# Bidirectional delta-rule recurrence block with convolution branch, gating and output projection

A Trainium2 kernel in Tile, and a series of changes to it. Each change is traced through the code, then its result is given.

Phase 1 normalises and modulates the input, projects it with F32R high and low parts, and spills per-chunk operands to DRAM. Phase 2 walks 17 stages of two direction groups with eight units each: `partM` forms masked products on the PE, `partI` inverts small triangular blocks on GpSimd through DRAM, `partW`, `partU` and `partB` build the `g.E` tiles, and `partS` steps the recurrent state. The strings `ORDER` and `ORDER_END` set where the generators of the next stage, and the rest of this stage's `partB`, advance among the eight steps of `partS`. Phase 3 multiplies by the output weights and applies the last gates and norm. Tile draws every semaphore and gives each tagged tile its slot at its first write.

## The inputs

The reference program's inputs, by name, type and shape:

~~~text
x_prompt: float32 [1, 128, 1024]
x_sample: float32 [1, 2048, 1024]
c: float32 [1, 1024]
state_wkv: float32 [1, 1, 2, 8, 64, 64]
c_ctx: float32 [1024]
w_ada: float32 [1, 1024, 3072]
b_ada: float32 [1, 3072]
norm_g: float32 [1, 1024]
w_in: float32 [1, 1024, 4096]
shift_mu: float32 [1, 3, 512]
decay_w0: float32 [1, 2, 512]
decay_down: float32 [1, 2, 1024, 64]
decay_up: float32 [1, 2, 64, 512]
iclr_bias: float32 [1, 2, 512]
iclr_down: float32 [1, 2, 1024, 64]
iclr_up: float32 [1, 2, 64, 512]
kk_scale: float32 [1, 512]
ka_scale: float32 [1, 512]
bonus_rk: float32 [1, 512]
gn_w: float32 [1, 512]
gn_b: float32 [1, 512]
conv_w: float32 [1, 3, 512]
w_out: float32 [1, 1024, 1024]
final_g: float32 [1024]
~~~

## The kernel

This version passes the check below. Parts that the changes do not touch are left out, as marked.

~~~python
import numpy as np
from contextlib import ExitStack
import concourse.bass as bass
from concourse import mybir
from concourse.masks import make_identity
F32 = mybir.dt.float32
F32R = mybir.dt.float32r
BF16 = mybir.dt.bfloat16
AF = mybir.ActivationFunctionType
ALU = mybir.AluOpType
PSUM = bass.MemoryType.PSUM
DRAM = bass.MemoryType.DRAM
NT = 2176
NCTX = 128
BLK = [(0, 384), (384, 384), (768, 384), (1152, 384), (1536, 384), (1920, 256)]
THIRD = [(0, 1), (2, 3), (4, 5)]
DEC = 0.6065306597126334
V_MU, V_W0, V_IB, V_KK, V_KA, V_RK, V_GW, V_GB, V_CW, V_NG, V_BSH, V_BSC, V_C, V_CC = (
    0, 12, 20, 28, 32, 36, 40, 44, 48, 60, 68, 76, 84, 92)
NV = 100
D_MU1, D_MUH, D_W0H, D_IBH, D_KA2, D_RKQ, D_GWH, D_GBH, D_CWH = 0, 12, 24, 32, 40, 44, 48, 52, 56
ND = 68
OPS = dict(al0=0, rh0=1, ka0=2, be0=3, be1=0, ka1=1, rh1=2, al1=3)
class Ctx:
    pass
class Pool:
    def __init__(self, K, name, side, bufs=1, space=None):
        kw = dict(space=space) if space else {}
        self.cm = K.tc.tile_pool(name=name, bufs=bufs, side=side, reuse_waits="tile", **kw)
        self.tile = self.cm.__enter__().tile
    def close(self):
        self.cm.__exit__(None, None, None)
def phase1(K):
    nc, tc, A, S = K.nc, K.tc, K.A, K.S
    V, G, P, T = nc.vector, nc.gpsimd, nc.scalar, nc.tensor
# ... lines 36 to 44 left out
    idt = cp.tile([128, 128], F32, name="idt")
    make_identity(nc, idt)
    vec = cp.tile([128, NV], F32, name="vec")
    nc.sync.dma_start(vec[:], A["vec"])
    ones = tp.tile([128, 128], F32, tag="pv", name="ones", bufs=1)
    nc.sync.dma_start(ones[:], A["cst"][:, 0:128])
    onr = cp.tile([128, 128], F32R, name="onr")
    V.tensor_copy(onr[:], ones[:])
    onf = cp.tile([128, 128], F32R, name="onf")
    V.tensor_scalar(onf[:], ones[:], 0.0, 1.0, ALU.mult, ALU.add)
    smask = ca.tile([128, 384], BF16, name="smask")
    eps = cp.tile([128, 1], F32, name="eps")
    V.memset(eps[:], 1e-6)
    nln2 = cp.tile([128, 1], F32, name="nln2")
    V.memset(nln2[:], -0.6931471805599453)
    dv = cp.tile([128, ND], F32, name="dv")
    def ts(o, i, s1, s2=None, o0=ALU.mult, o1=ALU.add, eng=V):
        if s2 is None:
            eng.tensor_scalar(o, i, s1, None, o0)
        else:
            eng.tensor_scalar(o, i, s1, s2, o0, o1)
# ... lines 66 to 73 left out
    def vcol(i):
        return vec[:, i:i + 1]
    def dcol(i):
        return dv[:, i:i + 1]
    def load_up():
        raw = ta_.tile([128, 2, 2, 512], F32, tag="x", name="upraw", bufs=1)
        for h in range(2):
            nc.sync.dma_start(raw[h * 64:h * 64 + 64], A["wup"].rearrange("n (d p) c -> p n d c", d=2))
        parts = ca.tile([128, 8, 512], F32R, tag="upx", name="ups")
        hi, lo = [parts[:, i:i + 4].rearrange("p (n d) c -> p n d c", d=2) for i in (0, 4)]
        for n in range(2):
            V.tensor_copy(hi[:, n], raw[:, n])
            V.tensor_tensor(lo[:, n], raw[:, n], hi[:, n].bitcast(F32), ALU.subtract)
            for d in range(2):
                up[n, d] = (hi[:, n, d], lo[:, n, d])
    kept = set()
    def load_w(cb):
        w = wp.tile([128, 2, 8, 128], F32R, tag="w", name=f"w{cb}_{K.u()}", bufs=4)
        if cb in kept:
            nc.sync.dma_start(w[:].bitcast(F32), S["wsp"][cb])
            return w
        raw = wp.tile([128, 8, 128], F32, tag="wr", name=f"wr{cb}_{K.u()}", bufs=2)
        nc.sync.dma_start(raw[:], A["win"][cb])
        P.copy(w[:, 0], raw[:])
        V.tensor_tensor(w[:, 1], raw[:], w[:, 0].bitcast(F32), ALU.subtract)
        nc.sync.dma_start(S["wsp"][cb], w[:].bitcast(F32))
        kept.add(cb)
        return w
    def run(gen):
        for _ in gen:
            pass
    def make_h(j, x):
        t0, n = BLK[j]
        xt, rt = x
        hh = (hr if j in (0, 3) else hl).tile([128, 2, 8, 384], F32R, tag="h", name=f"h{j}")
        hs[j] = hh
        segs = [(0, 128, 1), (128, n, 0)] if j == 0 else [(0, n, 0)]
        for k in range(8):
            if k and k % 2 == 0:
                yield k
            gs, sh = gsh[k // 4]
            for a, b, s in segs:
                c = slice(a, b)
                V.scalar_tensor_tensor(xt[:, k, c], xt[:, k, c], gs[:, k % 4, s:s + 1], rt[:, c], ALU.mult, ALU.mult)
                P.activation(hh[:, 0, k, c], xt[:, k, c], AF.Identity, bias=sh[:, k % 4, s:s + 1])
                V.scalar_tensor_tensor(hh[:, 1, k, c], xt[:, k, c], sh[:, k % 4, s:s + 1], hh[:, 0, k, c].bitcast(F32), ALU.add, ALU.subtract)
        yield 8
    def dense(w, hh, n, nm):
        ps = pmm.tile([128, 384], F32, tag="mm", name=f"mm{nm}_{K.u()}")
        products(ps, w, hh, n, range(8))
        return ps
    def products(ps, w, hh, n, ks):
        for k in ks:
            T.matmul(ps[:, :n], w[:, 0, k], hh[:, 0, k, :n], start=k == 0, stop=False)
            T.matmul(ps[:, :n], w[:, 0, k], hh[:, 1, k, :n], start=False, stop=False)
            T.matmul(ps[:, :n], w[:, 1, k], hh[:, 0, k, :n], start=False, stop=k == 7)
    sc = cp.tile([128, 8, 2], F32, name="silu_c")
    th = tp.tile([128, 8, 2], F32, tag="silth", name="silth")
# ... lines 132 to 136 left out
    def load_x(j, pool=ta_, tag="x"):
        t0, n = BLK[j]
        xt = pool.tile([128, 8, 384], F32, tag=tag, name=f"x{j}")
        nc.sync.dma_start(xt[:, :, :n], A["xt"].rearrange("(k p) t -> p k t", p=128)[:, :, t0:t0 + n])
        return xt
    scp = cp.tile([128, 8, 32], F32, name="scp")
    G.memset(scp[:], 0.0)
    V.tensor_copy(scp[:, :, 0:2], sc[:])
    sel = cp.tile([128, 2], F32, name="sel")
    nc.sync.dma_start(sel[:], A["cst"][:, 512:514])
    def mod_rows(ps, wt, ks):
        for i, k in enumerate(ks):
            q = 32 * (k % 4)
            T.matmul(ps[q:q + 32, :], scp[:, k, :], wt[:, i, :], start=k < 4, stop=k >= 4)
    def parts_of(t_, n, nm, eng):
        hi = ta_.tile([128, 384], F32R, tag="hsh", name=f"hsh{nm}", bufs=1)
        lo = ta_.tile([128, 384], F32R, tag="vt", name=f"hsl{nm}", bufs=1)
        P.copy(hi[:, :n], t_[:, :n])
        eng.tensor_tensor(lo[:, :n], t_[:, :n], hi[:, :n].bitcast(F32), ALU.subtract)
        return hi, lo
    def part_sum(o, t_, n, nm, eng=G):
        hi, lo = parts_of(t_, n, nm, eng)
        ps = pax.tile([128, 384], F32, tag="ax", name=f"ps{nm}")
        T.matmul(ps[:, :n], o[:], hi[:, :n], start=True, stop=False)
        T.matmul(ps[:, :n], o[:], lo[:, :n], start=False, stop=True)
        return ps
    def norm(*a):
        run(norm_steps(*a))
        return xb[a[0]]
    def norm_steps(j, xt, eng=G):
        t0, n = BLK[j]
        acc = ta_.tile([128, 384], F32, tag="kk" if j == 1 else "nrm", name=f"ssq{j}", bufs=1)
        P.activation(acc[:, :n], xt[:, 0, :n], AF.Square)
        for k in range(1, 8):
            sq = ta_.tile([128, 384], F32, tag="t", name=f"sqx{j}_{k}", bufs=2)
# ... lines 172 to 181 left out
    hsl = [hr.tile([128, 8, 512], F32, tag="h", name="wadas0")]
    hsl += [hl.tile([128, 12, 512], F32, tag="h", name=f"wadas{i}") for i in range(1, 3)]
# ... lines 184 to 187 left out
    def first_products(ws, ks):
        n = BLK[0][1]
        if ks[0] == 0:
            psf.extend(pmm.tile([128, 384], F32, tag="mm", name=f"mmf{i}_{K.u()}") for i in range(len(ws)))
        for ps, w in zip(psf[-len(ws):], ws):
            products(ps, w, hs[0], n, ks)
    psm = {}
    for i, b in enumerate((0, 2, 1, 3)):
        pr = pmm.tile([128, 512], F32, tag="mm", name=f"psrow{b}")
# ... lines 197 to 207 left out
        rows = tp.tile([128, 512], F32, tag="pv", name=f"modrow{b}", bufs=1)
        V.tensor_copy(rows[:], pr[:])
        hf = b % 2
        if hf not in psm:
            psm[hf] = pax.tile([128, 8, 2], F32, tag="ax", name=f"psmod{hf}")
        for cb in range(4):
            T.matmul(psm[hf][:, b // 2 * 4 + cb, :], rows[:, cb * 128:(cb + 1) * 128], sel[:], start=True, stop=True)
        if b >= 2:
            gs = cp.tile([128, 4, 2], F32, name=f"gs{hf}")
            sh = cp.tile([128, 4, 2], F32, name=f"sh{hf}")
# ... lines 218 to 233 left out
    NRAW = 2
    rawl = [cp.tile([128, 6, 66], F32, name=f"rawl{i}") for i in range(NRAW)]
    rawc = [cp.tile([128, 130], F32, name=f"rawc{i}") for i in range(1)]
# ... lines 237 to 242 left out
    NPP = 1
    pp = [[ca.tile([128, 6, 65], F32, name=f"pp{d}_{i}") for i in range(NPP)] for d in range(2)]
# ... lines 245 to 247 left out
    carry = cp.tile([128, 2, 3, 64], F32, name="vcarry")
    cnt = dict(raw=0, rawc=0, pp=0)
    def rot(lst, key):
        i = cnt[key]
        cnt[key] = i + 1
        return lst[i % len(lst)]
    def lat_off(j):
        return 128 if j == 0 else 0
    def shifted(ps, j, mi, g, nm, bufs=2):
        t0, n = BLK[j]
        lo = lat_off(j)
        R = (n - lo) // 64
        rp = rot(rawl, "raw")
        P.copy(rp[:, :R, 1:65], ps[:, lo:n].rearrange("p (r c) -> p r c", c=64))
        q1 = tp.tile([128, 384], F32, tag="q1", name=f"q1{nm}_{K.u()}", bufs=2)
        P.activation(q1[:, :n], ps[:, :n], AF.Identity, scale=dcol(D_MU1 + mi * 4 + g))
        s = tp.tile([128, 384], F32, tag="sh", name=f"sh{nm}_{K.u()}", bufs=2)
# ... lines 265 to 269 left out
        o = ta_.tile([128, 384], F32, tag="or" if nm == "v" else f"o{nm}", name=f"o{nm}_{K.u()}", bufs=bufs)
        V.scalar_tensor_tensor(o[:, :n], s[:, :n], dcol(D_MUH + mi * 4 + g), q1[:, :n], ALU.mult, ALU.add)
        return o
    def spill(name, g, j, t_, nm):
        t0, n = BLK[j]
        dst = S[f"ops{name[2]}"][OPS[name]] if name in OPS else S[name]
        nc.sync.dma_start(dst[g * 128:(g + 1) * 128, t0:t0 + n], t_[:, :n])
    def mixA(g, j, ws, hh, lw, pre):
        t0, n = BLK[j]
        nch = n // 64
        tl = lambda tag, b=1: (tp if tag == "sg" else ta_).tile([128, 384], F32, tag=tag, name=f"{tag}_{g}_{j}_{K.u()}", bufs=b)
# ... lines 281 to 295 left out
        for d in range(2):
            cs = slice(g * 128, g * 128 + 128)
            def lup(which):
                ps = pmm.tile([128, 384], F32, tag="mm", name=f"up{which}_{K.u()}")
                hi, lo = up[which, d]
                x = lw[which * 2 + d]
                T.matmul(ps[:, :n], hi[:, cs], x[:, :n], start=True, stop=False)
                T.matmul(ps[:, :n], lo[:, cs], x[:, :n], start=False, stop=True)
                return ps
# ... lines 305 to 346 left out
    def gateA(g, j, ws, hh, bsum):
        t0, n = BLK[j]
        tl = lambda tag, b=1: (tp if tag == "sg" else ta_).tile([128, 384], F32, tag=tag, name=f"{tag}_{g}_{j}_{K.u()}", bufs=b)
        wv, wg = ws
        vS = shifted(dense(wv, hh, n, "v"), j, 2, g, "v", 1)
        psv = pax.tile([128, 3, 128], F32, tag="ax", name=f"psv{g}_{j}")
        for i in range(n // 128):
            T.transpose(psv[:, i, :], vS[:, i * 128:(i + 1) * 128], idt[:])
        vt = ta_.tile([128, 3, 128], F32, tag="vt", name=f"vt{g}_{j}", bufs=1)
# ... lines 356 to 360 left out
        mn = ta_.tile([128, 3, 2], F32, tag="vmean", name=f"vmean{g}_{j}", bufs=1)
# ... lines 362 to 374 left out
    def convB(g, j, ws, hh):
        t0, n = BLK[j]
        lo = lat_off(j)
        R = (n - lo) // 64
# ... lines 379 to 381 left out
        ct = tp.tile([128, 384], F32, tag="q1", name=f"ct{g}_{j}", bufs=2)
# ... lines 383 to 385 left out
        def taps(o, prev, mid, nxt):
            ts(o, mid, cw[1])
            if prev is not None:
                V.scalar_tensor_tensor(o, prev, cw[0], o, ALU.mult, ALU.add)
            if nxt is not None:
                V.scalar_tensor_tensor(o, nxt, cw[2], o, ALU.mult, ALU.add)
        o = tp.tile([128, 7, 64], F32, tag="ob", name=f"ob{g}_{j}", bufs=2)
# ... lines 393 to 403 left out
        pv = tp.tile([128, 8, 64], F32, tag="pv", name=f"pv{g}_{j}", bufs=1)
# ... lines 405 to 421 left out
    def gateB(g, j, ws, hh, conv):
# ... lines 423 to 425 left out
        R = (n - lo) // 64
# ... lines 427 to 429 left out
        sg = tp.tile([128, 384], F32, tag="sg", name=f"sgb{g}_{j}", bufs=2)
# ... lines 431 to 433 left out
        bsv = tp.tile([128, 7, 64], F32, tag="pv", name=f"bsv{g}_{j}", bufs=1)
# ... lines 435 to 449 left out
    def gate_rows():
        for b in range(2):
            pr = pmm.tile([128, 512], F32, tag="mm", name=f"psgr{b}")
            for k2 in range(4):
                wt = wp.tile([128, 2, 512], F32, tag="wr", name=f"wgate{b}{k2}", bufs=2)
# ... lines 455 to 457 left out
            rows = tp.tile([128, 512], F32, tag="pv", name=f"gaterow{b}", bufs=1)
# ... lines 459 to 461 left out
            pg = pmm.tile([2, 512], F32, tag="mm", name=f"psgate{b}")
            T.matmul(pg[:], sel[:], rows[:], start=True, stop=True)
            gr = tp.tile([2, 512], F32, tag="pv", name=f"gate{b}", bufs=1)
# ... lines 465 to 468 left out
    def lora_down(j, wd, wi, pre):
        n = BLK[j][1]
        nm = j % 2
        lw = [ta_.tile([128, 384], F32R, tag=f"lw{i}_{nm}", name=f"lw{i}_{j}") for i in range(4)]
        for which, (w, fn) in enumerate(((wd, AF.Tanh), (wi, AF.Copy))):
            ps = pre[which] if pre else dense(w, hs[j], n, f"l{which}")
            f = tp.tile([128, 384], F32, tag="q1", name=f"lf{which}_{j}", bufs=2)
# ... lines 476 to 482 left out
    def coming(j, j2):
        yield from norm_steps(j, load_x(j))
        yield from make_h(j, xb[j])
        yield from norm_steps(j2, load_x(j2))
    for t3, js in enumerate(THIRD):
# ... lines 488 to 490 left out
        WA, WB = ((4, 0), (8, 12)), ((20, 24), (28, 16))
        early = gate_rows() if t3 == 0 else iter(())
        def prepare(j):
            if j not in hs:
                if t3 == 0:
                    pre[0] = psf[2:]
                    mraw = ta_.tile([128, 384], F32, tag="t", name="smaskraw", bufs=2)
                    nc.sync.dma_start(mraw[:], A["cst"][:, 128:512])
                    V.tensor_copy(smask[:], mraw[:])
                run(make_h(j, xb[j]))
            lws[j] = lora_down(j, wd, wi, psf[:2] if j == 0 else None)
# ... lines 502 to 528 left out
        def partB(g, j, h, wb):
            if h == 0:
                conv[g, j] = convB(g, j, wb, hs[j])
            else:
                gateB(g, j, wb, hs[j], conv.pop((g, j)))
# ... lines 534 to 556 left out
def layout(I):
    f = lambda n: np.asarray(I[n], np.float32)
    x = np.ascontiguousarray(np.concatenate([f("x_prompt")[0], f("x_sample")[0]], 0))
    xt = np.ascontiguousarray(x.T)
# ... lines 561 to 577 left out
    cst[:, 128:512] = (np.arange(384) % 64 != 0).astype(np.float32)
    return dict(x=x, xt=xt, win=win, wup=wup, wada=wada, vec=vec, cst=cst)
SCR = {}
for _d in range(2):
    SCR[f"ops{_d}"] = (4, 512, NT)
    SCR[f"pc{_d}"] = (512, 34)
SCR.update(vt=(NT, 512), sg=(512, NT), q=(512, NT), mixT=(1024, NT))
NST = 17
MORD = ("F", "GD", "", "Q")
ON_DVE = ""
LA = 3
NRR = 2
ORDER_END = ('LbbbL', 'UU', 'U', '', 'BBB', '', '', '', '')
ORDER = ('LbbbL', '', 'U', 'U', 'U', '', 'BBB', '', '')
def phase2(K):
    nc, tc, A, S = K.nc, K.tc, K.A, K.S
    V, G, P, T = nc.vector, nc.gpsimd, nc.scalar, nc.tensor
    D = nc.sync.dma_start
    MF, MG, ME = (0, 1), (0, 1), (2, 3)
    B = Ctx()
    O = Ctx()
    O.scaled = None
    def setup_first():
        O.r0 = Pool(K, "p2r0", "right")
        O.rI = Pool(K, "p2rI", "right")
        O.r1 = Pool(K, "p2r1", "right")
        O.pm = Pool(K, "p2m", "right", 2, PSUM)
        B.msk = O.r0.tile([128, 4, 128], F32, name="msk")
        B.mkg = O.r0.tile([128, 2, 128], F32, name="mkg")
        for i, j in enumerate((0, 2, 4, 5)):
            D(B.msk[:, i], A["msk"][:, j, 0:128])
        for i, j in enumerate((1, 3)):
            D(B.mkg[:, i], A["msk"][:, j, 64:192])
        B.I2 = O.r0.tile([128, 64], F32, name="I2")
        D(B.I2[:], A["i2"])
        B.idt = O.r0.tile([128, 128], F32, name="idt2")
        D(B.idt[:], A["idt"])
        B.hm = O.r0.tile([128, 2], F32, name="hm")
        D(B.hm[:], A["cst"][:, 514:516])
        B.slots = []
        for i in range(2):
            new_slot(O.r0)
        B.rr = ring(O.r1, NRR, [128, 5, 8, 64], "rr", presetR)
    def new_slot(pool):
        i = len(B.slots)
        B.slots.append([tuple(pool.tile([128, 8, w], F32, tag=f"{n}{i}{d}", name=f"{n}{i}{d}", bufs=1) for n, w in (("F", 128), ("GA", 128), ("Q", 64))) for d in range(2)])
    def spare(i, name, dt):
        tags = ["F10", "GA10", "F11", "GA11", "F00", "F01", "GA00", "GA01"]
        if i >= 8:
            return O.rI.tile([128, 1024], dt, tag="ab", name=name, bufs=2)
        return O.r0.tile([128, 1024], dt, tag=tags[i], name=name, bufs=1)
    def setup_rest():
        O.l0 = Pool(K, "p2l0", "left")
        O.l1 = Pool(K, "p2l1", "left")
        O.p2 = Pool(K, "p2s", "left", 2, PSUM)
        O.pS = Pool(K, "p2S", "left", 4, PSUM)
        O.r2 = Pool(K, "p2r2", "right")
        new_slot(O.r2)
        cp = O.l0
        vec = cp.tile([128, 4], F32, name="vec2")
        D(vec[:], A["vec"][:, V_GW:V_GW + 4])
        B.gwh = cp.tile([128, 4], F32, name="gwh")
        V.tensor_scalar(B.gwh[:], vec[:], 0.5, None, ALU.mult)
        B.geps = cp.tile([128, 1], F32, name="geps")
        V.memset(B.geps[:], 64e-5)
        B.pc = cp.tile([64, 2, 8, 34], F32, name="pc")
        for d in range(2):
            D(B.pc[:, d], S[f"pc{d}"].rearrange("(e c) n -> c e n", c=64))
        lt = ring(O.l1, 2, [128, 2, 8, 128], "stl", lambda t_: presetS(vl(t_)))
        rt = ring(O.l1, 2, [128, 2, 2, 8, 64], "str", presetS)
        B.lt, B.rt = lambda: vl(lt()), rt
        B.bu = O.l1.tile([128, 16, 32], F32, name="bu")
        B.zb = O.l1.tile([128, 2, 8, 64], F32, name="zb")
        zero(B.zb)
    def ring(pool, n, shape, name, init=None):
        l = [pool.tile(shape, F32, name=f"{name}{i}") for i in range(n)]
        if init:
            for t_ in l:
                init(t_)
        st = [0]
        def get():
            st[0] += 1
            return l[(st[0] - 1) % n]
        return get
    def copy(k, dst, src, negate=False):
        if negate:
            if k in ON_DVE:
                V.tensor_scalar(dst, src, -1.0, None, ALU.mult)
            else:
                P.activation(dst, src, AF.Copy, scale=-1.0)
        else:
            (V.tensor_copy if k in ON_DVE else P.copy)(dst, src)
    def zero(t_):
        G.memset(t_[:], 0.0)
    i2b = lambda n: B.I2[:].unsqueeze(1).broadcast_to((128, n, 64))
    def presetR(t_):
        V.tensor_copy(t_[:, 2], i2b(8))
    def vl(t_):
        return t_[:].rearrange("p h u (b t) -> p b h u t", b=2)
    def presetS(t_):
        for hd in range(2):
            V.tensor_copy(t_[0:64, 0, hd], B.I2[0:64].unsqueeze(1).broadcast_to((64, 8, 64)))
    def tl(shape, tag, b, pool=None, dt=F32):
        return (pool or O.l0).tile(shape, dt, tag=tag, name=f"{tag}_{K.u()}", bufs=b)
    stages = []
    for p in range(4):
        for b in range(4):
            stages.append([(0, [(p, 2 + 8 * b + u) for u in range(8)], b), (1, [(p, 2 + 8 * (3 - b) + u) for u in range(8)], 3 - b)])
    stages.insert(15, [(d, [(u // 2, u % 2) for u in range(8)], None) for d in range(2)])
    def load(dst, d, k, units, part):
        a, b = part.start, part.stop
        p, c0 = units[0]
        n = len(units)
        src = S[f"ops{d}"][k]
        if p == units[-1][0]:
            D(dst[part], src[p * 128 + a:p * 128 + b, c0 * 64:(c0 + n) * 64].rearrange("p (u t) -> p u t", t=64))
        else:
            src = src[p * 128:(p + n // 2) * 128, 0:128].rearrange("(g p) t -> p g t", p=128)[part]
            for u in range(2):
                D(dst[part].rearrange("p (g u) t -> p u g t", u=2)[:, u], src[:, :, u * 64:u * 64 + 64])
    def load_v(dst, units):
        if units[0][0] == units[-1][0]:
            p, c0 = units[0]
            D(dst.rearrange("t u h v -> t u (h v)"), S["vt"][c0 * 64:(c0 + 8) * 64, p * 128:(p + 1) * 128].rearrange("(u t) c -> t u c", t=64))
        else:
            for u in range(2):
                D(dst.rearrange("t (g u) h v -> t u g (h v)", u=2)[:, u], S["vt"][u * 64:u * 64 + 64, :].rearrange("t (g c) -> t g c", g=4))
    H0, H1, FULL = slice(0, 64), slice(64, 128), slice(0, 128)
    def rows64(i):
        return slice(i * 64, i * 64 + 64)
    def place(u, hd):
        return hd if u < 4 else 1 - hd
    def load_stk(t_, g, k, us):
        units = g.units[us]
        p, c0 = units[0]
        src = S[f"ops{g.d}"][k]
        n = 4 if p == units[-1][0] else 2
        for i in range(4 // n):
            dst = t_[0:64, 1, :, us.start + n * i:us.start + n * (i + 1)]
            x = src[(p + i) * 128:(p + i + 1) * 128, c0 * 64:(c0 + n) * 64]
            if t_ is g.rt:
                D(dst.rearrange("c h u t -> c h (u t)"), x.rearrange("(h c) t -> c h t", h=2))
            else:
                for hd in range(2):
                    D(dst[:, hd], x[hd * 64:hd * 64 + 64].rearrange("c (u t) -> c u t", t=64))
    def half(g, n):
        h = n if g.d == 0 else 1 - n
        return slice(h * 4, h * 4 + 4)
    def partL(s):
        st = Ctx()
        st.g = []
        for gi, (d, units, blk) in enumerate(stages[s]):
            g = Ctx()
            st.g.append(g)
            g.d, g.units, g.blk = d, units, blk
            g.rr = B.rr()
            if blk is None:
                for i, k in ((0, 0), (1, 1), (3, 2), (4, 3)):
                    load(g.rr[:, i], d, k, units, FULL)
            else:
                p, c0 = units[0]
                src = S[f"ops{d}"][:, p * 128:(p + 1) * 128, c0 * 64:(c0 + 8) * 64]
                for i, k in ((0, 0), (3, 2)):
                    D(g.rr[:, i:i + 2].rearrange("p k u t -> p k (u t)"), src[k:k + 2].rearrange("k p t -> p k t"))
        return st
    def partM(s, st):
        at = S["at"][s]
        for gi, g in enumerate(st.g):
            d = g.d
            rr = g.rr
            g.F, g.GA, q = B.slots[s % LA][gi]
            g.Q = q[:].rearrange("p (k u) t -> p k (u t)", u=2)
            def transposes():
                pq = O.pm.tile([128, 4, 128], F32, tag="m", name=f"psQ{s}_{gi}")
                for k in range(4):
                    T.transpose(pq[:, k, :], rr[:, 4, 2 * k:2 * k + 2, :].rearrange("p u t -> p (u t)"), B.idt[:])
                copy("q", g.Q, pq[:])
            def product(dst, w, x, mask, nm):
                ps = [O.pm.tile([128, 4, 128], F32, tag="m", name=f"ps{nm}{s}_{gi}_{m}") for m in range(2)]
                for i in range(4):
                    for m in range(2):
                        for hd in range(2):
                            u, r = m * 4 + i, rows64(hd)
                            T.matmul(ps[m][rows64(place(u, hd)), i, :].rearrange("p (a b) -> p a b", b=64), w[r, u, :], x[r, :, u, :], start=True, stop=True)
                for m in range(2):
                    V.tensor_tensor(dst[:, m * 4:m * 4 + 4, :], ps[m][:], mask.unsqueeze(1).broadcast_to((128, 4, 128)), ALU.mult)
            def blocks():
                dg = tl([128, 8, 32], "dg", 1, O.rI)
                P.activation(dg[:], g.GA[:, :, 64:96], AF.Identity, scale=B.hm[:, 0:1])
                V.scalar_tensor_tensor(dg[:], g.GA[:, :, 96:128], B.hm[:, 1:2], dg[:], ALU.mult, ALU.add)
                nc.scalar.dma_start(at[gi * 8:gi * 8 + 8].rearrange("u s b j i -> (s b j) u i"), dg[:])
            ops = dict(Q=transposes, F=lambda: product(g.F, rr[:, 0], rr[:, 2:4], B.msk[:, MF[d]], "F"),
                       G=lambda: product(g.GA, rr[:, 4], rr[:, 1::-1], B.mkg[:, MG[d]], "G"), D=blocks)
            for piece in MORD:
                for c in piece:
                    ops[c]()
                yield
    def partI(s, st):
        at = S["at"][s]
        ab = tl([128, 32, 32], "ab", 2, O.rI)
        for h in range(2):
            D(ab[h * 64:h * 64 + 64].rearrange("p j i -> p (j i)"), at.rearrange("u s b j i -> (u s b) (j i)"))
        zt = tl([128, 16, 32], "zt", 2, O.rI)
        zf = zt[:].rearrange("p a b -> p (a b)")
        tmp = tl([128, 512], "ztmp", 1, O.rI)
        dg = tl([128, 16], "dgp", 1, O.rI)
        G.memset(zt[:], 0.0)
        for h in range(2):
            G.memset(zf[h * 64:(h + 1) * 64, h:512:34], 1.0)
        G.tensor_copy(dg[:], ab[:].rearrange("p j i -> p (j i)")[:, 1:1024:66])
        G.tensor_scalar(zf[0:64, 1:512:34], dg[0:64], -1.0, None, ALU.mult)
        tv = tmp[:].rearrange("p (j m) -> p j m", m=16)
        G.tensor_tensor(tv, ab[:, :, 0:32:2], dg[:].unsqueeze(1).broadcast_to((128, 32, 16)), ALU.mult)
        G.tensor_tensor(ab[:, :, 1:32:2], ab[:, :, 1:32:2], tv, ALU.subtract)
        for m in range(15):
            j, kn, n = 2 * m, m + 1, 30 - 2 * m
            tv = tmp[:, :kn * 2 * n].rearrange("p (q r i) -> p q r i", r=2, i=n)
            G.tensor_tensor(tv, ab[:, j:j + 2, j + 2:32].unsqueeze(1).broadcast_to((128, kn, 2, n)),
                            zt[:, :kn, j:j + 2].unsqueeze(3).broadcast_to((128, kn, 2, n)), ALU.mult)
            for r in range(2):
                G.tensor_tensor(zt[:, :kn, j + 2:32], zt[:, :kn, j + 2:32], tv[:, :, r], ALU.subtract)
        G.dma_start(S["zt"][s].rearrange("h u s b q i -> (h u s b) (q i)"), zf)
    def first_states(g):
        for u, (p, c) in enumerate(g.units):
            if g.blk is None and c == g.d:
                G.memset(g.sv[0:64, u], 0.0)
            elif g.blk is not None and c == (2 if g.d == 0 else 33):
                D(g.sv[0:64, u], S["sti"][:, g.d, 2 * p:2 * p + 2, :])
    def center_states():
        x = O.rI.tile([64, 16, 64], F32, tag="ab", name="st0", bufs=2)
        D(x[:], A["st0"].rearrange("k d h v -> k (d h) v"))
        mn = O.rI.tile([64, 16], F32, tag="dgp", name="st0mean", bufs=1)
        V.tensor_reduce(mn[:], x[:], mybir.AxisListType.X, ALU.add)
        V.tensor_scalar(mn[:], mn[:], -1.0 / 64, None, ALU.mult)
        V.tensor_tensor(x[:], x[:], mn[:].unsqueeze(2).broadcast_to((64, 16, 64)), ALU.add)
        D(S["sti"].rearrange("k d h v -> k (d h) v"), x[:])
    def partW(s, st):
        for g in st.g:
            g.lt, g.rt = B.lt(), B.rt()
            g.fs, g.gs = (g.lt, g.rt) if g.d == 0 else (g.rt, g.lt)
            g.E = []
        for n in range(2):
            for g in st.g:
                us = half(g, n)
                load_stk(g.fs, g, 2, us)
                load_stk(g.gs, g, 1, us)
                for i in range(2):
                    copy("g", g.gs[64:128, 1, i, us], g.GA[rows64(place(us.start, i)), us, 0:64])
                    k = us.start // 2
                    copy("h", g.gs[64:128, 0, :, us.start + i:us.stop:2], g.Q[i * 64:i * 64 + 64, k:k + 2].rearrange("p k (h c) -> p h k c", h=2))
                if n == 0:
                    g.sv = tl([128, 8, 2, 64], "sv", 4)
                    load_v(g.sv[64:128], g.units)
                    first_states(g)
            if n == 0:
                st.zc = tl([128, 16, 32], "zc", 1, O.l1)
                for h in range(2):
                    D(st.zc[h:128:2], S["zt"][s][h].rearrange("u s b q i -> (s b q) u i"))
            yield
    def partU(s, st):
        st.zr = tl([128, 16, 32], "zr", 1, O.l1)
        r = V.transpose(st.zr[:].rearrange("p u i -> p (u i)"), st.zc[:].rearrange("p u i -> p (u i)"))
        if O.scaled is not None:
            tc.add_manual_dep(r.ins, O.scaled.name, mybir.DependencyInfo(mybir.DependencyClass.NoSync, mybir.DependencyReason.DATA), reason="order")
        yield
        pu = O.p2.tile([128, 16, 32], F32, tag="s", name=f"psU{s}")
        rows = [(slice(sl * 64, sl * 64 + 32), slice(sl * 64 + 32, sl * 64 + 64)) for sl in range(2)]
        for u in range(16):
            for r0, r1 in rows:
                T.matmul(pu[r1, u, :], st.g[u // 8].GA[r0, u % 8, 96:128], st.zr[r0, u, :], start=True, stop=True)
        for r0, r1 in rows:
            copy("u", B.bu[r1], pu[r1])
        yield
        pw = O.p2.tile([128, 16, 32], F32, tag="s", name=f"psW{s}")
        for u in range(16):
            for r0, r1 in rows:
                T.matmul(pw[r0, u, :], B.bu[r1, u, :], st.zc[r1, u, :], start=True, stop=True)
        zf = B.zb[:].rearrange("p d u c -> p (d u) c")
        for r0, r1 in rows:
            for r, c in ((r0, slice(0, 32)), (r1, slice(32, 64))):
                copy("z", zf[r, :, c], st.zc[r])
            copy("n", zf[r0, :, 32:64], pw[r0], True)
        yield
    ynew = {}
    held = {}
    pend = []
    def partB(s, st):
        for n in range(2):
            px = []
            for gi, g in enumerate(st.g):
                g.E.append(tl([128, 4, 2, 128], "E", 4))
                px.append(O.p2.tile([128, 4, 128], F32, tag="s", name=f"psX{s}_{gi}_{n}"))
            for i in range(4):
                for gi, g in enumerate(st.g):
                    u = half(g, n).start + i
                    for r in range(2):
                        T.matmul(px[gi][rows64(r if gi == 0 else 1 - r), i, :], B.zb[rows64(r), gi, u, :], g.F[rows64(r), u, :], start=True, stop=True)
            for gi, g in enumerate(st.g):
                us = half(g, n)
                for hd in range(2):
                    r = place(us.start, hd)
                    copy("x" if hd else "y", g.fs[64:128, :, hd, us], px[gi][rows64(r if gi == 0 else 1 - r)].rearrange("p u (b t) -> p b u t", b=2), True)
            yield
            for h2 in range(2):
                for gi, g in enumerate(st.g):
                    us = half(g, n)
                    k = (h2 if g.d == 0 else 1 - h2) * 2
                    pe = O.p2.tile([128, 2, 2, 128], F32, tag="s", name=f"psE{s}_{gi}_{n}{h2}")
                    for i in range(2):
                        for hd in range(2):
                            T.matmul(pe[:, i, hd, :].rearrange("p (b t) -> p b t", b=2), g.lt[:, :, hd, us.start + k + i].rearrange("p b t -> p (b t)"), g.rt[:, :, hd, us.start + k + i], start=True, stop=True)
                    V.tensor_tensor(g.E[n][:, k:k + 2].rearrange("p a b c -> p (a b) c"), pe[:].rearrange("p a b c -> p (a b) c"),
                                    B.msk[:, ME[g.d]].unsqueeze(1).broadcast_to((128, 4, 128)), ALU.mult)
                yield
    def partS(s, st, nxt):
        sp = {}
        for i in range(8):
            for gi, g in enumerate(st.g):
# ... lines 896 to 903 left out
                m, q = (u % 2, u // 2) if ctx else (u // 4, u % 4)
                if i == 0 and not ctx and gi in held:
                    G.tensor_copy(sv[0:64, u], held.pop(gi)[:])
                if i % 4 == 0:
                    sp[gi] = O.pS.tile([128, 4, 2, 64], F32, tag="S", name=f"psS{s}_{gi}_{i}")
                for hd in range(2):
                    T.matmul(sp[gi][:, q, hd, :], g.E[n][:, k, hd, :], sv[:, u, hd, :], start=True, stop=True)
                if not (lastc and not ctx):
                    if ctx and lastc:
                        so = tl([64, 2, 64], "so", 2)
                        dst = so[:]
                    elif (not ctx) and i == 7:
                        if nxt.g[gi].blk is None:
# ... lines 917 to 944 left out
    def finish(p, blk, y):
# ... lines 946 to 949 left out
        else:
            parts = [(p, slice(0, 512))]
        def fetch(nm, t_):
            if blk is None:
                D(t_[:].rearrange("p (g t) -> p g t", t=128), S[nm][:, 0:128].rearrange("(g p) t -> p g t", p=128))
            else:
                D(t_[:], S[nm][p * 128:(p + 1) * 128, t0:t0 + 512])
# ... lines 957 to 975 left out
        pt = O.p2.tile([128, 512], F32, tag="s", name=f"psT{K.u()}")
        for i in range(4):
            if blk is None:
                dst = pt[:, i * 128:i * 128 + 128]
            else:
                dst = pt[:].rearrange("p (m q t) -> p m q t", m=2, q=4)[:, :, i]
            T.transpose(dst, y[:, i], B.idt[:])
        o = tl([128, 512], "yo", 1)
        for g_, cs in parts:
# ... lines 985 to 995 left out
    def first(s):
        sts[s] = partL(s)
        yield from partM(s, sts[s])
        partI(s, sts[s])
    def early():
        setup_first()
        center_states()
        for s in range(2):
            yield from first(s)
    def main():
        setup_rest()
        run = lambda gen: [None for _ in gen]
        W = partW(0, sts[0])
        next(W)
# ... lines 1010 to 1017 left out
        for s in range(NST):
            st = sts.pop(s)
            more = s + 1 < NST
            W = partW(s + 1, sts[s + 1]) if more else iter(())
            uu = partU(s + 1, sts[s + 1]) if more else iter(())
            own, bb = bb, partB(s + 1, sts[s + 1]) if more else iter(())
            gens = dict(L=W, b=own, U=uu, B=bb)
            def emit(k):
                for c in (ORDER if s < NST - 2 else ORDER_END)[k]:
                    next(gens[c], None)
            if s < NST - 1:
# ... lines 1029 to 1032 left out
            if s == NST - 3:
                O.pm.close()
                O.r2.close()
                O.r1.close()
                K.weights()
                tail = K.ahead()
            if s == NST - 1:
                O.l1.close()
                run(tail)
                tail = K.tail()
# ... lines 1043 to 1086 left out
def phase3(K):
    nc, tc, A, S = K.nc, K.tc, K.A, K.S
    V, G, P, T = nc.vector, nc.gpsimd, nc.scalar, nc.tensor
    D = nc.sync.dma_start
    O = Ctx()
    wk = {}
    CONV, ATT = (4, 5, 6, 7), (0, 1, 2, 3)
    TILES = [5, 6, 7, 8, 9, 10, 11, 12, 0, 13, 14, 15, 16, 1, 2, 3, 4]
    AHEAD = TILES[:3]
    z0 = {}
    def load_k(k, hi, lo, eng):
        raw = O.r.tile([128, 1024], F32, tag="raw", name=f"woraw{k}", bufs=2)
        D(raw[:], A["wout"][k * 128:(k + 1) * 128, :])
        P.copy(hi[:], raw[:])
        eng.tensor_tensor(lo[:], raw[:], hi[:].bitcast(F32), ALU.subtract)
        wk[k] = (hi, lo)
    def load_m(pool, i, ks, b):
        t0 = i * 128
        a = "c" if ks is CONV else "a"
        mx = O.r.tile([128, 4, 128], F32, tag="raw", name=f"mx{a}{i}", bufs=2)
        D(mx[:], S["mixT"].rearrange("(k p) t -> p k t", p=128)[:, ks[0]:ks[0] + 4, t0:t0 + 128])
        mh = pool.tile([128, 4, 128], F32R, tag=f"mh{a}", name=f"mh{a}{i}", bufs=b)
        ml = pool.tile([128, 4, 128], F32R, tag=f"ml{a}", name=f"ml{a}{i}", bufs=b)
        P.copy(mh[:], mx[:])
        V.tensor_tensor(ml[:], mx[:], mh[:].bitcast(F32), ALU.subtract)
        return mh, ml
    def products(ps, ms, cs, ks, start, stop):
        mh, ml = ms
        for n, k in enumerate(ks):
            hi, lo = wk[k]
            T.matmul(ps[:], mh[:, n], hi[:, cs], start=start and n == 0, stop=False)
            T.matmul(ps[:], mh[:, n], lo[:, cs], start=False, stop=False)
            T.matmul(ps[:], ml[:, n], hi[:, cs], start=False, stop=stop and n == 3)
    HALF = [slice(0, 512), slice(512, 1024)]
    def weights():
        O.r = Pool(K, "p3r", "right")
        O.pr = Pool(K, "p3pr", "right", 2, PSUM)
        O.pu = O.pr
        for k in CONV:
            load_k(k, *[O.r.tile([128, 1024], F32R, name=f"wo{a}{k}") for a in "hl"], V)
        z0[AHEAD[0]] = O.r.tile([128, 1024], F32, name="z0_0")
    def ahead():
        for i in AHEAD:
            ms = load_m(O.r, i, CONV, 1)
            if i not in z0:
                z0[i] = K.spare(5 + len(z0), f"z0_{i}", F32)
            for h in range(2):
                ps = O.pr.tile([128, 512], F32, tag="u", name=f"psa{i}_{h}")
                products(ps, ms, HALF[h], CONV, True, True)
                P.copy(z0[i][:, HALF[h]], ps[:])
                yield
    def tail():
# ... lines 1139 to 1141 left out
        gb = O.l.tile([128, 2, 1024], F32, name="gb")
        for s in range(2):
            D(gb[:, s], S["gate"][s:s + 1, :].broadcast_to((128, 1024)))
        fg = O.l.tile([128, 1024], F32, name="fg")
        D(fg[:], A["fg"].broadcast_to((128, 1024)))
        eps = O.l.tile([128, 1], F32, name="eps3")
        V.memset(eps[:], 1e-6)
        yield
        def tl(shape, tag, i, dt=F32, b=2):
            return O.l.tile(shape, dt, tag=tag, name=f"{tag}{i}", bufs=b)
        for i in TILES:
# ... lines 1153 to 1163 left out
            for n, cs in enumerate(HALF):
                ps = O.pu.tile([128, 512], F32, tag="u", name=f"psu{i}_{cs.start}")
# ... lines 1166 to 1182 left out
    def rest(gen):
        O.pl = Pool(K, "p3pl", "left", 6, PSUM)
        O.pu = O.pl
        for _ in gen:
            pass
        for p in (O.pl, O.pr, O.l, O.r):
            p.close()
    K.weights, K.ahead, K.tail, K.rest = weights, ahead, tail, rest
def layout3(I):
    f = lambda n: np.asarray(I[n], np.float32)
    return dict(wout=np.ascontiguousarray(f("w_out")[0]), bgate=np.ascontiguousarray(f("b_ada")[:, 2048:]),
                fg=np.ascontiguousarray(f("final_g")[None]))
def build(nc, tc, A, outs):
    K = Ctx()
    K.nc, K.tc, K.A = nc, tc, A
    n = [0]
    def u():
        n[0] += 1
        return n[0]
# ... lines 1202 to 1211 left out
def kernel(**inputs):
# ... lines 1213 to 1215 left out
    L = {**layout(inputs), **layout2(inputs), **layout3(inputs)}
    nc = _bacc.Bacc("TRN2", target_bir_lowering=False, num_devices=1)
    arrays = {f"in_{k}": v for k, v in L.items()}
    A = {k: nc.dram_tensor(f"in_{k}", v.shape, F32, kind="ExternalInput").ap() for k, v in L.items()}
    outs = {"y": nc.dram_tensor("out_y", (NT, 1024), F32, kind="ExternalOutput").ap(),
            "nst": nc.dram_tensor("out_nst", (64, 2, 8, 64), F32, kind="ExternalOutput").ap()}
# ... lines 1222 to 1227 left out
~~~

## The check

Each version is built for the chip and then run in the instruction-level simulator with its race detector on. The run must end, and the outputs must be finite and agree with the reference within bounds. A version can fail by a data race (a PSUM bank conflict among them), a semaphore race, a deadlock, NaN or inf, wrong values, a read of memory that it has not written, or a refusal by the build. The simulator fills memory that was never written with NaN and refuses most reads of bytes that still belong to an earlier tile. Tile gives a tile its slot at its first write; tiles of one tag take their slots in the order in which the code first writes them, while other ready work may be reordered; a deadlock over slots is found when the kernel is built.

## Change 1, to the kernel above

This one passes the check and is taken as given; some later changes start from it.

~~~diff
--- before.py
+++ after.py
@@ -587,7 +587,7 @@
 ON_DVE = ""
 LA = 3
 NRR = 2
-ORDER_END = ('LbbbL', 'UU', 'U', '', 'BBB', '', '', '', '')
+ORDER_END = ('LbbbL', 'UU', 'U', '', '', '', '', '', 'BBB')
 ORDER = ('LbbbL', '', 'U', 'U', 'U', '', 'BBB', '', '')
 def phase2(K):
     nc, tc, A, S = K.nc, K.tc, K.A, K.S
@@ -1003,6 +1003,9 @@
         for s in range(2):
             yield from first(s)
     def main():
+        with tc.manual_schedule(engines={mybir.EngineType.PE}):
+            main_()
+    def main_():
         setup_rest()
         run = lambda gen: [None for _ in gen]
         W = partW(0, sts[0])
~~~

## Change 2, on top of change 1

~~~diff
--- before.py
+++ after.py
@@ -587,7 +587,7 @@
 ON_DVE = ""
 LA = 3
 NRR = 2
-ORDER_END = ('LbbbL', 'UU', 'U', '', '', '', '', '', 'BBB')
+ORDER_END = ('LbbbL', 'UU', 'U', '', 'BBB', '', '', '', '')
 ORDER = ('LbbbL', '', 'U', 'U', 'U', '', 'BBB', '', '')
 def phase2(K):
     nc, tc, A, S = K.nc, K.tc, K.A, K.S
~~~

The change moves the three `B` steps of `ORDER_END` back from entry 8 to entry 4, while `main_` stays under `tc.manual_schedule` for the PE. Two things are to be checked: whether `partB` still takes its steps before the next stage's `partS` reads `g.E`, and whether the "E" and "s" slots it needs at entry 4 are freed by matmuls earlier in the PE's order, at every stage.

For stage 16, `UU` and `U` stand at entries 1 and 2 of stage 15, `BBB` at entry 4 fills `E[0]`, and `run(own)` at the start of stage 16 fills `E[1]`. The order of `partB` before the next `partS` holds.

`stages.insert(15, ...)` makes stage 15 the one with `blk` None, and s = 15 takes `ORDER_END`. There `q` is `u // 2`, so each four steps of `partS` take one unit of every pair, and all four "E" tiles of stage 15 are read again in the last four steps. Entry 4 stands before these. `BBB` then writes `psE` of both groups for `h2` = 0, which fills both "s" slots. Their `V.tensor_tensor` needs a fifth "E" tile while 4 of 4 slots are held. The first `psE` of `h2` = 1 needs a third "s" slot.

The PE keeps code order, so it stops at that matmul. The "s" slot waits for the `tensor_tensor`, that waits for an "E" slot, that waits for the last `partS` matmuls, and these stand behind the stopped matmul. The circle closes.

Verdict: it deadlocks.

Result: the version deadlocked.

~~~text
DeadlockException: Deadlock detected!
Tile woh2_17496 (needed by I-17500, InstTensorCopy from kernel.py::1103) is waiting for a slot of tag 'F10' of pool 'p2r0' (bufs=1); all of that tag's slots are held by F10_9272.
Tile sg_1465_18023 (needed by I-18024, InstDMACopy from kernel.py::956) is waiting for a slot of tag 'sg' of pool 'p2l0' (bufs=1); all of that tag's slots are held by sg_1458_17445.
Tile woh3_17502 (needed by I-17506, InstTensorCopy from kernel.py::1103) is waiting for a slot of tag 'F11' of pool 'p2r0' (bufs=1); all of that tag's slots are held by F11_9275.
Tile mxa5_17521 (needed by I-17522, InstDMACopy from kernel.py::1110) is waiting for a slot of tag 'raw' of pool 'p3r' (bufs=2); all of that tag's slots are held by woraw2_17498, woraw3_17504.
[cut]
~~~

## Change 3, on top of change 1

This one passes the check and is taken as given; a later change starts from it.

~~~diff
--- before.py
+++ after.py
@@ -617,7 +617,8 @@
         B.slots = []
         for i in range(2):
             new_slot(O.r0)
-        B.rr = ring(O.r1, NRR, [128, 5, 8, 64], "rr", presetR)
+        B.bd = ring(O.r1, 2, [128, 8, 128], "bd", zero)
+        B.rr = ring(O.r1, 2, [128, 5, 8, 64], "rr", presetR)
     def new_slot(pool):
         i = len(B.slots)
         B.slots.append([tuple(pool.tile([128, 8, w], F32, tag=f"{n}{i}{d}", name=f"{n}{i}{d}", bufs=1) for n, w in (("F", 128), ("GA", 128), ("Q", 64))) for d in range(2)])
~~~

## Change 4, on top of change 3

~~~diff
--- before.py
+++ after.py
@@ -648,7 +648,7 @@
         rt = ring(O.l1, 2, [128, 2, 2, 8, 64], "str", presetS)
         B.lt, B.rt = lambda: vl(lt()), rt
         B.bu = O.l1.tile([128, 16, 32], F32, name="bu")
-        B.zb = O.l1.tile([128, 2, 8, 64], F32, name="zb")
+        B.zb = O.l1.tile([128, 2, 8, 128], F32, name="zb")
         zero(B.zb)
     def ring(pool, n, shape, name, init=None):
         l = [pool.tile(shape, F32, name=f"{name}{i}") for i in range(n)]
@@ -704,10 +704,9 @@
             for u in range(2):
                 D(dst.rearrange("t (g u) h v -> t u g (h v)", u=2)[:, u], S["vt"][u * 64:u * 64 + 64, :].rearrange("t (g c) -> t g c", g=4))
     H0, H1, FULL = slice(0, 64), slice(64, 128), slice(0, 128)
-    def rows64(i):
-        return slice(i * 64, i * 64 + 64)
-    def place(u, hd):
-        return hd if u < 4 else 1 - hd
+    def make_bd(t_, src):
+        copy("b", t_[0:64, :, 64:128], src[0:64])
+        copy("c", t_[64:128, :, 0:64], src[64:128])
     def load_stk(t_, g, k, us):
         units = g.units[us]
         p, c0 = units[0]
@@ -746,6 +745,9 @@
         for gi, g in enumerate(st.g):
             d = g.d
             rr = g.rr
+            pb, qb = B.bd(), B.bd()
+            make_bd(pb, rr[:, 0])
+            make_bd(qb, rr[:, 4])
             g.F, g.GA, q = B.slots[s % LA][gi]
             g.Q = q[:].rearrange("p (k u) t -> p k (u t)", u=2)
             def transposes():
@@ -753,22 +755,20 @@
                 for k in range(4):
                     T.transpose(pq[:, k, :], rr[:, 4, 2 * k:2 * k + 2, :].rearrange("p u t -> p (u t)"), B.idt[:])
                 copy("q", g.Q, pq[:])
-            def product(dst, w, x, mask, nm):
-                ps = [O.pm.tile([128, 4, 128], F32, tag="m", name=f"ps{nm}{s}_{gi}_{m}") for m in range(2)]
+            def product(h, dst, w, x, mask, nm):
+                ps = O.pm.tile([128, 4, 128], F32, tag="m", name=f"ps{nm}{s}_{gi}_{h}")
                 for i in range(4):
-                    for m in range(2):
-                        for hd in range(2):
-                            u, r = m * 4 + i, rows64(hd)
-                            T.matmul(ps[m][rows64(place(u, hd)), i, :].rearrange("p (a b) -> p a b", b=64), w[r, u, :], x[r, :, u, :], start=True, stop=True)
-                for m in range(2):
-                    V.tensor_tensor(dst[:, m * 4:m * 4 + 4, :], ps[m][:], mask.unsqueeze(1).broadcast_to((128, 4, 128)), ALU.mult)
+                    u = h * 4 + i
+                    T.matmul(ps[:, i, :].rearrange("p (a b) -> p a b", b=64), w[:, u, :], x[:, :, u, :], start=True, stop=True)
+                V.tensor_tensor(dst[:, h * 4:h * 4 + 4, :], ps[:], mask.unsqueeze(1).broadcast_to((128, 4, 128)), ALU.mult)
             def blocks():
                 dg = tl([128, 8, 32], "dg", 1, O.rI)
                 P.activation(dg[:], g.GA[:, :, 64:96], AF.Identity, scale=B.hm[:, 0:1])
                 V.scalar_tensor_tensor(dg[:], g.GA[:, :, 96:128], B.hm[:, 1:2], dg[:], ALU.mult, ALU.add)
                 nc.scalar.dma_start(at[gi * 8:gi * 8 + 8].rearrange("u s b j i -> (s b j) u i"), dg[:])
-            ops = dict(Q=transposes, F=lambda: product(g.F, rr[:, 0], rr[:, 2:4], B.msk[:, MF[d]], "F"),
-                       G=lambda: product(g.GA, rr[:, 4], rr[:, 1::-1], B.mkg[:, MG[d]], "G"), D=blocks)
+            F = lambda h: product(h, g.F, pb, rr[:, 2:4], B.msk[:, MF[d]], "F")
+            GA = lambda h: product(h, g.GA, qb, rr[:, 1::-1], B.mkg[:, MG[d]], "G")
+            ops = dict(Q=transposes, F=lambda: F(0), f=lambda: F(1), G=lambda: GA(0), g=lambda: GA(1), D=blocks)
             for piece in MORD:
                 for c in piece:
                     ops[c]()
@@ -823,7 +823,8 @@
                 load_stk(g.fs, g, 2, us)
                 load_stk(g.gs, g, 1, us)
                 for i in range(2):
-                    copy("g", g.gs[64:128, 1, i, us], g.GA[rows64(place(us.start, i)), us, 0:64])
+                    r = slice(64 - i * 64, 128 - i * 64)
+                    copy("g", g.gs[64:128, 1, i, us], g.GA[r, us, 0:64])
                     k = us.start // 2
                     copy("h", g.gs[64:128, 0, :, us.start + i:us.stop:2], g.Q[i * 64:i * 64 + 64, k:k + 2].rearrange("p k (h c) -> p h k c", h=2))
                 if n == 0:
@@ -855,29 +856,23 @@
                 T.matmul(pw[r0, u, :], B.bu[r1, u, :], st.zc[r1, u, :], start=True, stop=True)
         zf = B.zb[:].rearrange("p d u c -> p (d u) c")
         for r0, r1 in rows:
-            for r, c in ((r0, slice(0, 32)), (r1, slice(32, 64))):
-                copy("z", zf[r, :, c], st.zc[r])
-            copy("n", zf[r0, :, 32:64], pw[r0], True)
+            for r in (r0, r1):
+                copy("z", zf[r, :, r], st.zc[r])
+            copy("n", zf[r0, :, r1], pw[r0], True)
         yield
     ynew = {}
     held = {}
     pend = []
     def partB(s, st):
         for n in range(2):
-            px = []
-            for gi, g in enumerate(st.g):
-                g.E.append(tl([128, 4, 2, 128], "E", 4))
-                px.append(O.p2.tile([128, 4, 128], F32, tag="s", name=f"psX{s}_{gi}_{n}"))
-            for i in range(4):
-                for gi, g in enumerate(st.g):
-                    u = half(g, n).start + i
-                    for r in range(2):
-                        T.matmul(px[gi][rows64(r if gi == 0 else 1 - r), i, :], B.zb[rows64(r), gi, u, :], g.F[rows64(r), u, :], start=True, stop=True)
             for gi, g in enumerate(st.g):
                 us = half(g, n)
+                g.E.append(tl([128, 4, 2, 128], "E", 4))
+                px = O.p2.tile([128, 4, 128], F32, tag="s", name=f"psX{s}_{gi}_{n}")
+                for i in range(4):
+                    T.matmul(px[:, i, :], B.zb[:, gi, us.start + i, :], g.F[:, us.start + i, :], start=True, stop=True)
                 for hd in range(2):
-                    r = place(us.start, hd)
-                    copy("x" if hd else "y", g.fs[64:128, :, hd, us], px[gi][rows64(r if gi == 0 else 1 - r)].rearrange("p u (b t) -> p b u t", b=2), True)
+                    copy("x" if hd else "y", g.fs[64:128, :, hd, us], px[64 - hd * 64:128 - hd * 64].rearrange("p u (b t) -> p b u t", b=2), True)
             yield
             for h2 in range(2):
                 for gi, g in enumerate(st.g):
@@ -1004,9 +999,6 @@
         for s in range(2):
             yield from first(s)
     def main():
-        with tc.manual_schedule(engines={mybir.EngineType.PE}):
-            main_()
-    def main_():
         setup_rest()
         run = lambda gen: [None for _ in gen]
         W = partW(0, sts[0])
~~~

The change feeds full-height matmuls from block-structured `B.bd` and a wider `B.zb`, splits `product` into halves under separate `ops` letters, and drops the manual PE schedule. Two things are to be checked: whether the off-block parts of `B.bd` and `B.zb` are zero at every matmul, and whether the letters in `MORD` write all eight units of `g.F` and `g.GA` before they are read.

`ring` calls `zero` on both `B.bd` tiles, and `make_bd` writes only `t_[0:64, :, 64:128]` and `t_[64:128, :, 0:64]`. `zero(B.zb)` clears the wider tile, and `partU` writes only `zf[r, :, r]` and `zf[r0, :, r1]`, which stay inside the two 64 by 64 diagonal blocks. The off-block parts are zero at every matmul.

`product` now covers units `h * 4` to `h * 4 + 3`. The letters `F` and `G` call it with h = 0, `f` and `g` with h = 1. `MORD` is still `("F", "GD", "", "Q")`, so h = 1 never runs. In stage 0, group 0, `G` writes units 0 to 3 of tile `GA00`, and `D` then runs `P.activation(dg[:], g.GA[:, :, 64:96], AF.Identity, scale=B.hm[:, 0:1])` over all eight units.

Units 4 to 7 of `GA00` were never written under this tile, so their bytes still belong to whatever held them before, and the read is refused. `g.F` lacks the same four units, but `partB` reads it only after `blocks` has run, so `GA00` is met first.

Verdict: it reads memory that it has not written, or goes out of bounds.

Result: the version read memory that it had not written, or went out of bounds.

~~~text
RuntimeError: Attempt to read data for sbuf tensor GA00_9267 (id: 1202) accessed memory that's potentially conflicting with
  - h3_3599 (line 108, 
~~~

## Change 5, to the kernel above

This one passes the check and is taken as given; a later change starts from it.

~~~diff
--- before.py
+++ after.py
@@ -617,7 +617,8 @@
         B.slots = []
         for i in range(2):
             new_slot(O.r0)
-        B.rr = ring(O.r1, NRR, [128, 5, 8, 64], "rr", presetR)
+        B.bd = ring(O.r1, 2, [128, 8, 128], "bd", zero)
+        B.rr = ring(O.r1, 2, [128, 5, 8, 64], "rr", presetR)
     def new_slot(pool):
         i = len(B.slots)
         B.slots.append([tuple(pool.tile([128, 8, w], F32, tag=f"{n}{i}{d}", name=f"{n}{i}{d}", bufs=1) for n, w in (("F", 128), ("GA", 128), ("Q", 64))) for d in range(2)])
~~~

## Change 6, on top of change 5

~~~diff
--- before.py
+++ after.py
@@ -87,6 +87,7 @@
             for d in range(2):
                 up[n, d] = (hi[:, n, d], lo[:, n, d])
     kept = set()
+    late = []
     def load_w(cb):
         w = wp.tile([128, 2, 8, 128], F32R, tag="w", name=f"w{cb}_{K.u()}", bufs=4)
         if cb in kept:
@@ -583,10 +584,9 @@
     SCR[f"pc{_d}"] = (512, 34)
 SCR.update(vt=(NT, 512), sg=(512, NT), q=(512, NT), mixT=(1024, NT))
 NST = 17
-MORD = ("F", "GD", "", "Q")
+MORD = ("Ff", "GgD", "", "Q")
 ON_DVE = ""
 LA = 3
-NRR = 2
 ORDER_END = ('LbbbL', 'UU', 'U', '', 'BBB', '', '', '', '')
 ORDER = ('LbbbL', '', 'U', 'U', 'U', '', 'BBB', '', '')
 def phase2(K):
@@ -648,7 +648,7 @@
         rt = ring(O.l1, 2, [128, 2, 2, 8, 64], "str", presetS)
         B.lt, B.rt = lambda: vl(lt()), rt
         B.bu = O.l1.tile([128, 16, 32], F32, name="bu")
-        B.zb = O.l1.tile([128, 2, 8, 64], F32, name="zb")
+        B.zb = O.l1.tile([128, 2, 8, 128], F32, name="zb")
         zero(B.zb)
     def ring(pool, n, shape, name, init=None):
         l = [pool.tile(shape, F32, name=f"{name}{i}") for i in range(n)]
@@ -704,10 +704,9 @@
             for u in range(2):
                 D(dst.rearrange("t (g u) h v -> t u g (h v)", u=2)[:, u], S["vt"][u * 64:u * 64 + 64, :].rearrange("t (g c) -> t g c", g=4))
     H0, H1, FULL = slice(0, 64), slice(64, 128), slice(0, 128)
-    def rows64(i):
-        return slice(i * 64, i * 64 + 64)
-    def place(u, hd):
-        return hd if u < 4 else 1 - hd
+    def make_bd(t_, src):
+        copy("b", t_[0:64, :, 64:128], src[0:64])
+        copy("c", t_[64:128, :, 0:64], src[64:128])
     def load_stk(t_, g, k, us):
         units = g.units[us]
         p, c0 = units[0]
@@ -746,6 +745,9 @@
         for gi, g in enumerate(st.g):
             d = g.d
             rr = g.rr
+            pb, qb = B.bd(), B.bd()
+            make_bd(pb, rr[:, 0])
+            make_bd(qb, rr[:, 4])
             g.F, g.GA, q = B.slots[s % LA][gi]
             g.Q = q[:].rearrange("p (k u) t -> p k (u t)", u=2)
             def transposes():
@@ -753,22 +755,20 @@
                 for k in range(4):
                     T.transpose(pq[:, k, :], rr[:, 4, 2 * k:2 * k + 2, :].rearrange("p u t -> p (u t)"), B.idt[:])
                 copy("q", g.Q, pq[:])
-            def product(dst, w, x, mask, nm):
-                ps = [O.pm.tile([128, 4, 128], F32, tag="m", name=f"ps{nm}{s}_{gi}_{m}") for m in range(2)]
+            def product(h, dst, w, x, mask, nm):
+                ps = O.pm.tile([128, 4, 128], F32, tag="m", name=f"ps{nm}{s}_{gi}_{h}")
                 for i in range(4):
-                    for m in range(2):
-                        for hd in range(2):
-                            u, r = m * 4 + i, rows64(hd)
-                            T.matmul(ps[m][rows64(place(u, hd)), i, :].rearrange("p (a b) -> p a b", b=64), w[r, u, :], x[r, :, u, :], start=True, stop=True)
-                for m in range(2):
-                    V.tensor_tensor(dst[:, m * 4:m * 4 + 4, :], ps[m][:], mask.unsqueeze(1).broadcast_to((128, 4, 128)), ALU.mult)
+                    u = h * 4 + i
+                    T.matmul(ps[:, i, :].rearrange("p (a b) -> p a b", b=64), w[:, u, :], x[:, :, u, :], start=True, stop=True)
+                V.tensor_tensor(dst[:, h * 4:h * 4 + 4, :], ps[:], mask.unsqueeze(1).broadcast_to((128, 4, 128)), ALU.mult)
             def blocks():
                 dg = tl([128, 8, 32], "dg", 1, O.rI)
                 P.activation(dg[:], g.GA[:, :, 64:96], AF.Identity, scale=B.hm[:, 0:1])
                 V.scalar_tensor_tensor(dg[:], g.GA[:, :, 96:128], B.hm[:, 1:2], dg[:], ALU.mult, ALU.add)
                 nc.scalar.dma_start(at[gi * 8:gi * 8 + 8].rearrange("u s b j i -> (s b j) u i"), dg[:])
-            ops = dict(Q=transposes, F=lambda: product(g.F, rr[:, 0], rr[:, 2:4], B.msk[:, MF[d]], "F"),
-                       G=lambda: product(g.GA, rr[:, 4], rr[:, 1::-1], B.mkg[:, MG[d]], "G"), D=blocks)
+            F = lambda h: product(h, g.F, pb, rr[:, 2:4], B.msk[:, MF[d]], "F")
+            GA = lambda h: product(h, g.GA, qb, rr[:, 1::-1], B.mkg[:, MG[d]], "G")
+            ops = dict(Q=transposes, F=lambda: F(0), f=lambda: F(1), G=lambda: GA(0), g=lambda: GA(1), D=blocks)
             for piece in MORD:
                 for c in piece:
                     ops[c]()
@@ -823,7 +823,8 @@
                 load_stk(g.fs, g, 2, us)
                 load_stk(g.gs, g, 1, us)
                 for i in range(2):
-                    copy("g", g.gs[64:128, 1, i, us], g.GA[rows64(place(us.start, i)), us, 0:64])
+                    r = slice(64 - i * 64, 128 - i * 64)
+                    copy("g", g.gs[64:128, 1, i, us], g.GA[r, us, 0:64])
                     k = us.start // 2
                     copy("h", g.gs[64:128, 0, :, us.start + i:us.stop:2], g.Q[i * 64:i * 64 + 64, k:k + 2].rearrange("p k (h c) -> p h k c", h=2))
                 if n == 0:
@@ -855,29 +856,23 @@
                 T.matmul(pw[r0, u, :], B.bu[r1, u, :], st.zc[r1, u, :], start=True, stop=True)
         zf = B.zb[:].rearrange("p d u c -> p (d u) c")
         for r0, r1 in rows:
-            for r, c in ((r0, slice(0, 32)), (r1, slice(32, 64))):
-                copy("z", zf[r, :, c], st.zc[r])
-            copy("n", zf[r0, :, 32:64], pw[r0], True)
+            for r in (r0, r1):
+                copy("z", zf[r, :, r], st.zc[r])
+            copy("n", zf[r0, :, r1], pw[r0], True)
         yield
     ynew = {}
     held = {}
     pend = []
     def partB(s, st):
         for n in range(2):
-            px = []
-            for gi, g in enumerate(st.g):
-                g.E.append(tl([128, 4, 2, 128], "E", 4))
-                px.append(O.p2.tile([128, 4, 128], F32, tag="s", name=f"psX{s}_{gi}_{n}"))
-            for i in range(4):
-                for gi, g in enumerate(st.g):
-                    u = half(g, n).start + i
-                    for r in range(2):
-                        T.matmul(px[gi][rows64(r if gi == 0 else 1 - r), i, :], B.zb[rows64(r), gi, u, :], g.F[rows64(r), u, :], start=True, stop=True)
             for gi, g in enumerate(st.g):
                 us = half(g, n)
+                g.E.append(tl([128, 4, 2, 128], "E", 4))
+                px = O.p2.tile([128, 4, 128], F32, tag="s", name=f"psX{s}_{gi}_{n}")
+                for i in range(4):
+                    T.matmul(px[:, i, :], B.zb[:, gi, us.start + i, :], g.F[:, us.start + i, :], start=True, stop=True)
                 for hd in range(2):
-                    r = place(us.start, hd)
-                    copy("x" if hd else "y", g.fs[64:128, :, hd, us], px[gi][rows64(r if gi == 0 else 1 - r)].rearrange("p u (b t) -> p b u t", b=2), True)
+                    copy("x" if hd else "y", g.fs[64:128, :, hd, us], px[64 - hd * 64:128 - hd * 64].rearrange("p u (b t) -> p b u t", b=2), True)
             yield
             for h2 in range(2):
                 for gi, g in enumerate(st.g):
~~~

The change replaces half-height matmuls with full-height ones over `B.bd` and a wider `B.zb`, splits `product` in halves, extends `MORD` to call them, and removes `NRR`. Two things are to be checked: whether `make_bd`, `partW`, `partU` and `partB` agree on which rows hold each head, and whether the two-tile ring `B.bd` keeps `pb` and `qb` intact, with zeros off the blocks, until their products have run.

A matmul computes `lhsT.T @ rhs` (the Trainium skill, "TensorE: Matmul & The Clock Gate"). `make_bd` puts head 0, rows 0:64, in columns 64:128 and head 1 in columns 0:64, so `product` leaves head i in rows `64 - i * 64` to `128 - i * 64` for every unit. `partW` reads exactly those rows. `partU` works inside each 64-row half, and `zf[r, :, r]` and `zf[r0, :, r1]` make `B.zb` block-diagonal, so `px` keeps the halves and `partB` reads `px[64 - hd * 64:128 - hd * 64]`. The masks suit either half: the version it starts from used each half for both heads through `place`.

Each group calls `B.bd()` twice, so group 1 reuses both tiles of group 0. `make_bd` of group 1 is traced after all of group 0's `MORD` pieces, and Tile makes it wait for those matmuls. It overwrites the same two blocks; the rest stays zero from the ring's `zero`. `"Ff"` and `"GgD"` write units 0 to 7 of `g.F` and `g.GA`, and `D` reads `g.GA` only after both halves.

Verdict: it passes the check.

Result: the version passed the check.

## Change 7, to the kernel above

~~~diff
--- before.py
+++ after.py
@@ -822,7 +822,8 @@
                 load_stk(g.fs, g, 2, us)
                 load_stk(g.gs, g, 1, us)
                 for i in range(2):
-                    copy("g", g.gs[64:128, 1, i, us], g.GA[rows64(place(us.start, i)), us, 0:64])
+                    r = slice(64 - i * 64, 128 - i * 64)
+                    copy("g", g.gs[64:128, 1, i, us], g.GA[r, us, 0:64])
                     k = us.start // 2
                     copy("h", g.gs[64:128, 0, :, us.start + i:us.stop:2], g.Q[i * 64:i * 64 + 64, k:k + 2].rearrange("p k (h c) -> p h k c", h=2))
                 if n == 0:
~~~

The change makes `partW` take head `i` of `g.GA` from rows `64 - i * 64` to `128 - i * 64` for both halves of the units, instead of from `rows64(place(us.start, i))`. Two things are to be checked: whether these rows are where `product` puts head `i` for every unit in `us`, and whether `g.gs[64:128]` holds the same head in its `g.GA` and `g.Q` parts.

`product` writes head `hd` of unit `u` to `ps[m][rows64(place(u, hd)), i, :]`, and `place` returns `hd` for `u < 4` and `1 - hd` otherwise. Head 0 of units 0 to 3 thus lies in rows 0:64 of `g.GA`, and head 0 of units 4 to 7 in rows 64:128. The new `r` is 64:128 for i = 0 and 0:64 for i = 1. For `us` = 4:8 this is where head `i` lies. For `us` = 0:4 it is the other head's rows.

`g.Q` comes from transposes whose columns are `(h c)`, so `g.gs[64:128, 0, h, ...]` holds head h. The copies from `px` still use `place` and give `g.fs` its true head. For units 0 to 3, `g.gs[64:128, 1, i, us]` now holds the other head beside them.

The `psE` matmul contracts `g.lt` with `g.rt` over 128 rows for each `hd`, so half of the units in every stage mix two heads in `g.E`. All bytes read are written and ordered, so the run ends finite, and `partS` carries wrong states and outputs.

Verdict: it gives wrong values.

Result: the version gave wrong values.

~~~text
output 0 (1, 128, 1024): relative error 2.304e-01 (under 2e-2 is asked for); farthest at (0, 13, 16): 10.744078636169434 for 19.180604934692383
output 1 (1, 2048, 1024): relative error 2.361e-01 (under 2e-2 is asked for); farthest at (0, 1212, 387): -9.669881820678711 for 6.665056228637695
output 2 (1, 1, 2, 8, 64, 64): relative error 2.766e-01 (under 2e-2 is asked for); farthest at (0, 0, 1, 0, 63, 12): -14.515430450439453 for -8.082341194152832
~~~
